# A change to a kernel

A Trainium2 kernel in raw Bass. Each change is traced through the code before it is run; then its result is given, and at the end why.

## The inputs

From the reference program:

~~~python
D_MODEL = 1024
BATCH = 1
SEQ = 256
DEPTH = 1
HEAD_DIM = 64
SWA_HEADS = 4
SWA_KV_HEADS = 2
SWA_WINDOW = 128
SWA_BLOCK = 128
MOBA_HEADS = 4
MOBA_BLOCK = 256
MOBA_TOPK = 3
MOBA_QCHUNK = 64
DN_HEADS = 4
DN_HEAD_DIM = 128
DN_CONV = 4
DN_CHUNK = 64
D_FF = 2816
FFN_CONV = 3
NORM_EPS = 1e-6
NEG_INF = -1e30
SWA_Q = SWA_HEADS * HEAD_DIM
SWA_KV = SWA_KV_HEADS * HEAD_DIM
MOBA_W = MOBA_HEADS * HEAD_DIM
DN_W = DN_HEADS * DN_HEAD_DIM
MIX_WIDTH = SWA_Q + MOBA_W + DN_W
IN_SPLIT_SIZES = (SWA_Q, SWA_KV, SWA_KV, MOBA_W, MOBA_W, MOBA_W, 3 * DN_W, DN_W, DN_HEADS, DN_HEADS)
IN_WIDTH = SWA_Q + 2 * SWA_KV + 3 * MOBA_W + 4 * DN_W + 2 * DN_HEADS
N_META = 16
CHUNK = 128
PAD = CHUNK - N_META
CONF_WIDTH = D_MODEL
CONF_KERNEL = 31
SSM_INNER = 2 * D_MODEL
SSM_HEAD_DIM = 64
SSM_HEADS = SSM_INNER // SSM_HEAD_DIM
SSM_GROUPS = 4
SSM_STATE = 128
SSM_CONV = 7
XBC_WIDTH = SSM_INNER + 2 * SSM_GROUPS * SSM_STATE
N_BRANCHES = 2
N_EXPERTS = 16
CAPACITY_FACTOR = 2
def setup_inputs(seed=0):
    out = dict(first_inputs(seed))
    for name, value in second_inputs(seed + 1).items():
        if name != "x":
            out[name + "_2"] = value
    return out
def setup_inputs(seed=0):
    import zlib
    import numpy as np
    out = dict(_drawn_inputs(seed))
    spreads = {}
    factors = {'ffn_conv_b': 2.843,
     'w_norm_mix_2': 4.709,
     'b_conf_dw_2': 5.786,
     'conf_ln_g_2': 8.0,
     'conf_ln_b_2': 8.0,
     'b_ssm_conv_2': 5.005,
     'ssm_d_2': 8.0,
     'w_ssm_norm_2': 6.922,
     'w_norm_ffn_2': 6.382,
     'w_norm_final_2': 2.951}
    for name, (base, spread) in spreads.items():
        noise = np.random.default_rng([zlib.crc32(name.encode()), seed]).standard_normal(out[name].shape)
        drawn = base * np.exp(spread * noise) if base else spread * noise
        out[name] = __import__('jax').numpy.asarray(drawn.astype(out[name].dtype))
    for name, factor in factors.items():
        out[name] = (out[name] * factor).astype(out[name].dtype)
    return out
~~~

## The kernel

This version passes the check below. Parts that the changes do not touch are left out, as marked.

~~~python
from contextlib import ExitStack
import concourse.bass as bass
from concourse import mybir
F32 = mybir.dt.float32
ALU = mybir.AluOpType
ACT = mybir.ActivationFunctionType
AX = mybir.AxisListType.X
P = 128
S = 256
META = 16
T = META + S
D = 1024
DC = D // P
PW = 256
# ... lines 15 to 17 left out
NH = 8
DNH = 4
DFF = 2816
FB = DFF // P
SH = 32
SG = 4
# ... lines 24 to 28 left out
SQ = {"x": 0, "qk": 4, "o": 5, "mix": 6, "h": 10, "ffn": 14, "h1": 18, "conf": 22}
# ... lines 30 to 45 left out
for _name, _count in [("w_in", 13), ("w_out", 4), ("w_up", 22), ("mid", 40), ("ssm_out", 8), ("w_out_2", 4)]:
    PANELS[_name] = _n
    _n += _count
PANELS_N = _n
# ... lines 50 to 63 stand in the diff
             "conf_ready": ("bd_ready", 2), "conv6": ("conv_ready", 1), "csig_ready": ("expG_read", 1),
             "dt_copied": ("gate_w", 1), "dt_done": ("ba_done", 1), "dt_exp": ("exps_ready", 2),
             "dt_ln": ("ez_ready", 1), "dt_neg": ("heads_copied", 2), "dt_w": ("kb_ready", 2),
             "dta_ready": ("mixed_ready", 1), "e_ready": ("Y_done", 14), "esig_ready": ("gate_exp", 1),
# ... lines 68 to 72 left out
             "ln_ready": ("silu_ready", 2), "m_ready": ("BT_ready", 14), "mean_done": ("kk_done", 2),
             "mean_read": ("vn1_ready", 1), "merged_ready": ("vtok_ready", 2), "oh_ready": ("oh_ready", 0),
             "oh_turned": ("kq_done", 2), "pads_ready": ("ffn_pad", 1), "parts_squared": ("LT_ready", 2),
# ... lines 76 to 86 stand in the diff
        after = {name: count for name, (_, count) in CONTINUES.items()}
        def ev(name):
            name = CONTINUES[name][0] if name in CONTINUES else name
            if name not in events:
                events[name] = ctx.enter_context(nc.semaphore(name))
            return events[name]
        arena = ctx.enter_context(nc.sbuf_tensor("arena", [P, 53000], F32))
        top = [0]
# ... lines 95 to 107 left out
        G = [psum[:, 4 + b, :] for b in range(4)]
        ident, m_gt, m_lt = cut(P), cut(P), cut(P)
# ... lines 110 to 122 left out
        dense = [cut(11 * PW) for _ in range(2)]
        hT = cut(DC, T)
        def pcol(name, i=0):
            return par[:, PAR[name] + i:PAR[name] + i + 1]
# ... lines 127 to 130 left out
        rs = cut(512)
# ... lines 132 to 141 left out
        bias = cut(NH, S)
# ... lines 143 to 150 left out
        top[0] = mark_at
        ex12 = cut(12 * S)
        attn_end = max(attn_end, top[0], mark_at + 17 * 4 * P)
        top[0] = attn_end
# ... lines 155 to 163 left out
        top[0] = mark_at
# ... lines 165 to 176 left out
        top[0] = mark1
# ... lines 178 to 184 left out
        top[0] = mark1
        cpad = cut(DC, T + 30)
        bcf = cpad.rearrange("p a b -> p (a b)")[:, 0:DC * T].rearrange("p (a b) -> p a b", a=DC)
        cc = cut(DC, T)
# ... lines 189 to 194 stand in the diff
        m_f1 = cut(8, 2 * P)
        m_b1 = cut(8, META + P)
        m_f2 = cut(8, P)
        m_b2 = cut(8, T)
        rbc = cut(2, 8, T)
        xf, xb = cut(3, 512), cut(3, 512)
# ... lines 201 to 203 left out
        mask_f0, mask_b0, d16 = cut(T), cut(META), cut(META)
        mask8 = cut(8)
        ct, nct = cut(2, 64), cut(2, 64)
        c0, nc0 = cut(8), cut(4)
        t16, tb0 = cut(2, META), cut(META)
        dts = cut(3, 2 * SH)
        rrow = cut(T)
        rep16 = cut(8, META)
# ... lines 212 to 225 stand in the diff
        scr = nc.dram_tensor("scr", [4, 2, 8, T], F32).ap()
        top[0] = upper
        ring = [cut(4096) for _ in range(3)]
# ... lines 229 to 244 left out
        top[0] = mark1 + 8192
# ... lines 246 to 248 left out
        top[0] = base_dense + 4096
# ... lines 250 to 264 left out
        copied = [ev(f"pair{k}_copied") for k in range(2)]
# ... lines 266 to 271 left out
        def _(sp):
# ... lines 273 to 275 left out
            def panel(at):
# ... lines 277 to 281 left out
            def panels(at, count):
# ... lines 283 to 287 left out
                base = n[0]
# ... lines 289 to 300 left out
            base = n[0]
# ... lines 302 to 340 left out
        def _(pool):
# ... lines 342 to 346 left out
            g.affine_select(ident, ident, pattern=[[-1, P]], compare_op=ALU.not_equal, fill=1.0,
                            base=0, channel_multiplier=1).then_inc(ev("ident_ready"), 1)
# ... lines 349 to 360 left out
            g.affine_select(bias, bias, pattern=[[0, NH], [-1, S]], compare_op=ALU.is_ge, fill=NEG,
                            base=P, channel_multiplier=1)
# ... lines 363 to 365 left out
            for lv in range(7):
# ... lines 367 to 369 left out
                g.affine_select(up, src, pattern=[[-2 * s, P // (2 * s)], [0, s]], compare_op=ALU.is_ge, fill=0.0,
                                base=0, channel_multiplier=1)
            g.drain()
            for lv in range(7):
                s = 1 << lv
                up = lvl[:, lv, :].rearrange("p (b h r) -> p b h r", h=2, r=s)[:, :, 1, :]
                last = g.affine_select(up, up, pattern=[[2 * s, P // (2 * s)], [0, s]], compare_op=ALU.is_gt, fill=0.0,
# ... lines 377 to 396 left out
        def _(pe):
# ... lines 398 to 435 left out
            def sum_parts(bank, src, chunks, width):
                for c in range(chunks):
                    ins = mm(bank[:, 0:width], ones, src[:, c, 0:width], start=c == 0, stop=c == chunks - 1)
                return ins
# ... lines 440 to 641 left out
            def panel(src):
                k, m = n[0] % 2, n[0] // 2
                pe.wait_ge(slot_loaded[k], 16 * (m + 1))
                pe.wait_ge(copied[k], m)
# ... lines 646 to 651 left out
            def mid_panels(kinds):
                for kind, _ in kinds:
                    if kind == "out":
                        pe.wait_ge(ev("conf_ready"), after["conf_ready"] + 1)
                    panel(cc if kind == "out" else uT)
# ... lines 657 to 688 stand in the diff
                ins.then_inc(ev("xt_done"), 1)
            def ssm_cb(g):
                q = gq[g % 2]
                for ck, lhs in enumerate((q[:, 4, L1], q[:, 4, L2], x0rep[:, 4, :])):
                    pe.wait_ge(ev("x_ready"), after["x_ready"] + 3 * g + ck + 1)
                    ins = mm(G[ck][:, 0:T], lhs, q[:, 5, :], start=True, stop=True)
                ins.then_inc(ev("cb_done"), 1)
            def ssm_y(g):
                pe.wait_ge(ev("m_ready"), after["m_ready"] + g + 1)
                for b in range(4):
# ... lines 699 to 707 left out
                    ins.then_inc(ev("y_done"), 1)
            def ssm_sum(g):
                pe.wait_ge(ev("ysq_ready"), after["ysq_ready"] + g + 1)
                sum_parts(G[3], gq[g % 2], 4, T).then_inc(ev("ssum_done"), 1)
            def out_half(i):
                g, j = SSM_OUT[i]
                k = n[0] % 2
                into = pair[(base + g) % 2]
                pe.wait_ge(slot_loaded[k], 16 * (n[0] // 2 + 1))
                if j == 0:
                    pe.wait_ge(copied[(base + g) % 2], (base + g) // 2 + (g // 2))
                pe.wait_ge(ev("yn_ready"), 2 * j + 2)
                for b in range(2):
                    for c in range(DC):
                        ins = mm(into[:, b, 0:T], slot8[k][:, c, b * P:(b + 1) * P], zT[:, 8 * j + c, :],
# ... lines 723 to 764 stand in the diff
            def turn_part(i):
                pe.wait_ge(ev("hpart_ready"), i + 1)
                if i % 2:
# ... lines 768 to 774 left out
            def logits(first, last):
                pe.wait_ge(ev("hsq_ready"), last // 2)
# ... lines 777 to 894 left out
        def _(act):
# ... lines 896 to 902 left out
            def copy_panels(count, dst):
                base = n[0]
# ... lines 905 to 916 left out
            def sigmoid_ln(tmp, x, name):
                A(tmp, x, ACT.Abs)
                act.drain()
                A(tmp, tmp, ACT.Exp, scale=-1.0)
                act.drain()
                A(tmp, tmp, ACT.Ln, bias=ones[0:tmp.shape[0], 0:1]).then_inc(ev(name + "_ln"), 1)
# ... lines 923 to 926 left out
            def norm_scale(i, bank, width, scale=1.0 / D):
                act.wait_ge(ev("sum_ready"), i)
                A(rs[:, 0:width], bank[:, 0:width], ACT.Ln, scale=scale, bias=eps_t)
                act.drain()
                A(rs[:, 0:width], rs[:, 0:width], ACT.Exp, scale=-0.5).then_inc(ev("rs_ready"), 1)
# ... lines 932 to 1029 left out
            base = n[0]
# ... lines 1031 to 1049 left out
            A(al_col, al_col, ACT.Exp).then_inc(ev("row_exp"), 1)
            act.wait_ge(ev("pads_ready"), after["pads_ready"] + 1)
            def copy_panel(d):
                k, m = n[0] % 2, n[0] // 2
                act.wait_ge(panel_done[k], m + 1)
                A(d, pair[k][:, :, 0:T], ACT.Copy).then_inc(copied[k], 1)
                n[0] += 1
            def copy_mid(kinds):
                for kind, j in kinds:
                    if kind == "xbc":
                        g, b = j // 3, 2 * (j % 3)
# ... lines 1061 to 1069 stand in the diff
            def conf_first_taps(x):
                act.wait_ge(ev("cpad_ready"), x + 1)
                for c in range(4 * x, 4 * x + 4):
                    ins = A(cc[:, c, :], cpad[:, c, 0:T], ACT.Identity, scale=pcol("conf_w", c), bias=pcol("conf_b", c))
                ins.then_inc(ev("ctap_ready"), 1)
            def glu_gate(x):
                return raw_cf[:, 8 * x:8 * x + 8, :].rearrange("p (c h) t -> p c h t", h=2)[:, :, 1, :]
            def arg_exp(tmp, name, count, done):
                act.wait_ge(ev(name + "_arg"), count)
                A(tmp, tmp, ACT.Exp).then_inc(ev(done), 1)
# ... lines 1080 to 1094 stand in the diff
            def own_decays(g):
                act.wait_ge(ev("e_ready"), after["e_ready"] + 2 * g + 1)
                A(m_f1[:, :, 0:P], m_f1[:, :, 0:P], ACT.Exp)
                A(m_b1[:, :, 0:META], m_b1[:, :, 0:META], ACT.Exp)
                act.wait_ge(ev("e_ready"), after["e_ready"] + 2 * g + 2)
                A(m_f2, m_f2, ACT.Exp).then_inc(ev("w_done"), 1)
                if g < 3:
                    act.wait_ge(ev("w_done"), after["w_done"] + g + 1)
                    load_rows(g + 1)
            def z_ln(g):
                sigmoid_ln(zt if g < 3 else zt_last, zT[:, 4 * g:4 * g + 4, :], "z")
            def squares(g):
                act.wait_ge(ev("yz_ready"), g + 1)
                A(gq[g % 2][:, 0:4, :], zT[:, 4 * g:4 * g + 4, :], ACT.Square).then_inc(ev("ysq_ready"), 1)
                act.drain()
                for c in range(4 * g, 4 * g + 4):
                    ins = A(zT[:, c, :], zT[:, c, :], ACT.Copy, scale=pcol("ssm_norm", c))
                ins.then_inc(ev("yn_ready"), 1)
            A(rep16[0:META, :, :], ident[0:META, 0:META].unsqueeze(1).to_broadcast([META, 8, META]), ACT.Copy)
            A(sel, ident[0:64, 0:64].unsqueeze(2).to_broadcast([64, 64, META]), ACT.Copy).then_inc(ev("rep_ready"), 1)
            act.wait_ge(ev("dt_done"), after["dt_done"] + 1)
            A(dtx, G[1][0:64, 0:T], ACT.Identity, bias=dt_col).then_inc(ev("dt_copied"), 1)
            act.wait_ge(ev("dt_neg"), after["dt_neg"] + 1)
# ... lines 1118 to 1206 stand in the diff
            A(rs[:, 0:T], ssum, ACT.Ln, scale=1.0 / (2 * D), bias=eps_t)
            act.drain()
            A(rs[:, 0:T], rs[:, 0:T], ACT.Exp, scale=-0.5).then_inc(ev("rs_ready"), 1)
            for i in range(4):
                act.wait_ge(ev("hpart_ready"), i + 1)
                A(sqm[:, 2 * i:2 * i + 2, :], hT[:, 2 * i:2 * i + 2, 0:META], ACT.Square).then_inc(ev("hsq_ready"), 1)
# ... lines 1213 to 1263 left out
        def _(dve):
            v = nc.vector
            TS, TT, STT, CP = v.tensor_scalar, v.tensor_tensor, v.scalar_tensor_tensor, v.tensor_copy
            MUL, ADD, SUB, MAX = ALU.mult, ALU.add, ALU.subtract, ALU.max
            def sigmoid_arg(tmp, x, name, count=1):
                dve.wait_ge(ev(name + "_ln"), count)
                STT(tmp, x, 0.0, tmp, ALU.min, SUB).then_inc(ev(name + "_arg"), 1)
            v.memset(eps_t, EPS).then_inc(ev("eps_ready"), 1)
            def normed(dst, src, name, width):
                for c in range(DC):
                    ins = STT(dst(c), src(c), pcol(name, c), rs[:, 0:width], MUL, MUL)
                return ins
# ... lines 1276 to 1456 left out
            base = 13 + 4
            with dve.Fori(0, 11) as i:
                for j in range(2):
                    dve.wait_ge(copied[(base + j) % 2], i + ((base + j) // 2 + 1))
                for tap in range(3):
                    for half, dst in enumerate((gx, ux)):
                        for b in range(2):
                            off = FB * half + b
# ... lines 1465 to 1510 left out
            STT(dtr, dtx, 0.0, dtw, MAX, ADD).then_inc(ev("dtr_ready"), 1)
# ... lines 1512 to 1514 left out
            v.tensor_tensor_scan(rrow[0:64, :], full_row, dta, 0.0, MUL, ADD)
            dve.drain()
            TT(rrow[32:64, :], dta[32:64, :], rrow[32:64, :], SUB).then_inc(ev("rows_ready"), 1)
# ... lines 1518 to 1535 stand in the diff
                dve.wait_ge(ev("glu_exp"), after["glu_exp"] + x + 1)
                TT(cpad[:, 4 * x:4 * x + 4, 15:15 + T], glu(x)[:, :, 0, :], glu_t, MUL).then_inc(ev("cpad_ready"), 1)
            def silu(g):
# ... lines 1539 to 1557 stand in the diff
                    v.tensor_reduce(c0[:, 2 * g:2 * g + 2], t16, AX, ADD)
                    dve.drain()
                    TS(tb0, bank[:, T:T + n0], c0[:, 2 * g + 1:2 * g + 2], None, SUB)
                    TS(nc0[:, g:g + 1], c0[:, 2 * g:2 * g + 1], -1.0, None, MUL)
                    dve.drain()
                    STT(w0[:, g, 0:n0], bank[:, 0:n0], c0[:, 2 * g:2 * g + 1], tb0, SUB, ALU.min).then_inc(ev("c0_ready"), 1)
                    dve.drain()
            def scaled(dst, bank, ck, off):
                wt = dts[:, ck, off:off + 8].unsqueeze(2).to_broadcast([P, 8, 64])
# ... lines 1567 to 1577 stand in the diff
                TT(cb_f2, G[1][:, L2], m_le, MUL)
# ... lines 1579 to 1602 stand in the diff
                dve.wait_ge(ev("w_done"), after["w_done"] + g + 1)
                TT(m_b1[:, :, n0:n0 + P], m_f1[:, :, 0:P], over(cb_b1[:, n0:n0 + P], P), MUL)
                TT(m_b1[:, :, 0:n0], m_b1[:, :, 0:n0], over(cb_b1[:, 0:n0], n0), MUL)
# ... lines 1606 to 1611 left out
                dve.nop().then_inc(ev("m_ready"), 1)
            def ssm_out(g):
                for b in range(4):
                    dve.wait_ge(ev("y_done"), after["y_done"] + 4 * g + b + 1)
                    STT(gq[g % 2][:, b, :], gq[g % 2][:, b, :], d_col[:, 4 * g + b:4 * g + b + 1], G[b][:, 0:T], MUL,
                        ADD).then_inc(ev("y_read"), 1)
            def z_silu(g, tmp):
                zg = zT[:, 4 * g:4 * g + 4, :]
                dve.wait_ge(ev("z_exp"), after["z_exp"] + g + 1)
                TT(zg, zg, tmp, MUL)
            def gated(g):
                zg = zT[:, 4 * g:4 * g + 4, :]
                dve.drain()
# ... lines 1625 to 1678 stand in the diff
            TT(ssum, ssum, G[3][:, 0:T], ADD).then_inc(ev("ssum_ready"), 1)
            dve.wait_ge(ev("gsig_ready"), after["gsig_ready"] + 2)
            dve.wait_ge(ev("rs_ready"), 7)
            TT(gts[:, DC:2 * DC, :], gts[:, DC:2 * DC, :], rs[:, 0:T].unsqueeze(1).to_broadcast([P, DC, T]), MUL)
            base = 47 + len(MID)
            last_of = {SSM_OUT[i][0]: base + i for i in range(8)}
            for i in range(4):
                dve.drain()
                at = last_of[i]
                dve.wait_ge(panel_done[at % 2], at // 2 + 1)
                src = pair[(base + i) % 2]
                part = gts[:, DC + 2 * i:DC + 2 * i + 2, :]
                TT(part, part, src[:, :, 0:T], MUL).then_inc(copied[(base + i) % 2], 2)
# ... lines 1692 to 1790 left out
def blocks_of(w, first, last):
    import numpy as np
    w = np.asarray(w)[:, first:last]
    rows, cols = w.shape
    v = w.reshape(rows // P, P, cols // PW, PW).transpose(2, 1, 0, 3)
    return v.reshape(cols // PW, P, (rows // P) * PW)
def laid_out(inputs):
# ... lines 1798 to 1804 left out
    xbc = [block(4096 + P * b) for g in range(SG) for b in (4 * g, 4 * g + 1, 4 * g + 2, 4 * g + 3, 16 + g, 20 + g)]
    conf = [block(h * D + P * c) for c in range(DC) for h in range(2)]
# ... lines 1807 to 1853 left out
~~~

## The check

Each version is built for the chip and then run in the instruction-level simulator with its race detector on. The run must end, and the outputs must be finite and agree with the reference within bounds. A version can fail by a data race, a semaphore race, a deadlock, NaN or inf, wrong values, a read of memory that it has not written, or a refusal by the build. The simulator fills memory that was never written with NaN and refuses most reads of bytes that still belong to an earlier tile.

## Change 1, to the kernel above

~~~diff
--- before.py
+++ after.py
@@ -50,14 +50,16 @@
 def _run(kind, first, last):
     return [(kind, j) for j in range(first, last)]
 MID_OPEN = _run("xbc", 0, 3) + _run("conf", 0, 4)
-MID_A = [_run("z", 0, 2) + _run("xbc", 3, 6) + _run("conf", 4, 8) + _run("z", 2, 3),
-         _run("xbc", 6, 9) + _run("gate", 3, 8) + _run("z", 4, 6),
-         _run("out", 0, 3),
-         []]
-MID_B = [_run("z", 3, 4) + _run("gate", 0, 3),
-         _run("xbc", 9, 12) + _run("z", 6, 8),
-         _run("out", 3, 4)]
-MID = MID_OPEN + MID_A[0] + MID_B[0] + MID_A[1] + MID_B[1] + MID_A[2] + MID_B[2] + MID_A[3]
+MID_A = [_run("xbc", 3, 6) + _run("z", 0, 1),
+         _run("xbc", 6, 9) + _run("z", 2, 3),
+         _run("xbc", 9, 12) + _run("z", 4, 5),
+         _run("gate", 5, 7)]
+MID_B = [_run("z", 1, 2) + _run("conf", 4, 8),
+         _run("z", 3, 4) + _run("gate", 0, 4),
+         _run("z", 5, 8) + _run("gate", 4, 5),
+         _run("gate", 7, 8) + _run("out", 0, 4)]
+MID = MID_OPEN + [panel for g in range(SG) for panel in MID_A[g] + MID_B[g]]
+TAPS = [(0, 14, 12, 36), (8, 20, 12, 49), (8, 20, 12, 49)]
 SSM_OUT = [(0, 0), (1, 0), (0, 1), (1, 1), (2, 0), (2, 1), (3, 0), (3, 1)]
 CONTINUES = {"aff_ready": ("X_ready", 12), "aff_turned": ("PX_done", 12), "c0_ready": ("rn_sum", 4),
              "cb_done": ("bB_done", 2), "centred": ("ba_copied", 1), "conf_conv": ("ba_ready", 1),
@@ -76,11 +78,11 @@
              "pos_turned": ("o_done", 2), "rfin_ready": ("rn_ready", 1), "row_exp": ("ro_ln", 2),
              "rows_ready": ("st1_done", 1), "rst_ready": ("gsum_done", 1), "scattered": ("scattered", 0),
              "sig6": ("ro_ready", 1), "ss_ready": ("q_ready", 1), "ssum_done": ("probsT_done", 6),
-             "tap_ready": ("tok_copied", 4), "w0_ready": ("st1_copied", 1), "w_done": ("dec_read", 2),
-             "x0_ready": ("Y_copied", 14), "x_ready": ("PT_done", 14), "xg_ready": ("u_copied", 2),
-             "xg_turned": ("rhs_ready", 1), "xt_copied": ("XT_ready", 14), "xt_done": ("ro_sum", 2),
-             "y_done": ("scores_done", 2), "y_read": ("ex12_ready", 2), "ysq_ready": ("aT_ready", 2),
-             "z_exp": ("gate_ln", 1)}
+             "ssum_read": ("gate_w", 1), "tap_ready": ("tok_copied", 4), "w0_ready": ("st1_copied", 1),
+             "w_done": ("dec_read", 2), "x0_ready": ("Y_copied", 14), "x_ready": ("PT_done", 14),
+             "xg_ready": ("u_copied", 2), "xg_turned": ("rhs_ready", 1), "xt_copied": ("XT_ready", 14),
+             "xt_done": ("ro_sum", 2), "y_done": ("scores_done", 2), "y_read": ("ex12_ready", 2),
+             "ysq_ready": ("aT_ready", 2), "z_exp": ("gate_ln", 1)}
 def two_blocks(nc, a, out):
     with ExitStack() as ctx:
         events = {}
@@ -189,6 +191,7 @@
         raw_cf = cut(16, T)
         gts = raw_cf
         zT = cut(16, T)
+        xraw_all = arena[:, top[0]:top[0] + 12 * (T + 6)]
         xraw = [cut(6, T + 6) for _ in range(2)]
         gq = [cut(6, T) for _ in range(2)]
         upper = top[0]
@@ -212,14 +215,14 @@
         ssum = cut(T)
         assert top[0] <= 53000
         flat = lambda ap: ap.rearrange("p a b -> p (a b)")
-        x0rep = flat(m_b1)[:, 0:5 * P].rearrange("p (a b) -> p a b", a=5)
-        zt = flat(m_f1)[:, 0:4 * T].rearrange("p (a b) -> p a b", a=4)
-        conf_t = m_b2
+        x0rep = dense[0][:, DC * PW:DC * PW + 5 * P].rearrange("p (a b) -> p a b", a=5)
+        zt = flat(xf)[:, 0:4 * T].rearrange("p (a b) -> p a b", a=4)
+        conf_t = xraw_all[:, 0:DC * T].rearrange("p (a b) -> p a b", a=DC)
         glu_t = cc[:, 4:8, :]
         sel = flat(m_f1)[0:64, 0:64 * META].rearrange("p (a b) -> p a b", a=64)
         dtx, dte, dtw, dta, dtr, eq, full_row = [m_b2[0:64, k, :] for k in range(7)]
         dtrep = flat(m_f2)[0:64, 0:P].rearrange("p (r s) -> p r s", r=8)
-        zt_last = flat(xraw[0])[:, 0:4 * T].rearrange("p (a b) -> p a b", a=4)
+        zt_last = xraw_all[:, DC * T:(DC + 4) * T].rearrange("p (a b) -> p a b", a=4)
         gate_t = sq
         mo = cc
         six = sq.rearrange("p a b -> p (a b)")[:, 0:6 * T].rearrange("p (a b) -> p a b", a=6)
@@ -657,32 +660,33 @@
             n0 = META
             L1, L2 = slice(META, META + P), slice(META + P, T)
             def meta_rows():
+                at = T + n0
                 pe.wait_ge(ev("rows_ready"), after["rows_ready"] + 1)
-                nc.tensor.transpose(G[2][:, 0:64], rrow[0:64, L1], ident[0:64, 0:64])
-                nc.tensor.transpose(G[2][:, 64:128], rrow[0:64, L2], ident[0:64, 0:64])
-                nc.tensor.transpose(G[2][:, 128:192], dtr[:, L1], ident[0:64, 0:64])
-                nc.tensor.transpose(G[2][:, 192:256], dtr[:, L2], ident[0:64, 0:64])
+                nc.tensor.transpose(G[0][:, at:at + 64], rrow[0:64, L1], ident[0:64, 0:64])
+                nc.tensor.transpose(G[0][:, at + 64:at + 128], rrow[0:64, L2], ident[0:64, 0:64])
+                nc.tensor.transpose(G[1][:, at:at + 64], dtr[:, L1], ident[0:64, 0:64])
+                nc.tensor.transpose(G[1][:, at + 64:at + 128], dtr[:, L2], ident[0:64, 0:64])
                 pe.wait_ge(ev("rep_ready"), 2)
-                mm(G[2][:, 256:320], flat(dtrep), ident[0:64, 0:64], start=True, stop=True)
+                mm(G[3][:, at:at + 64], flat(dtrep), ident[0:64, 0:64], start=True, stop=True)
                 r16 = flat(rep16)[0:n0, :]
                 for k, m in enumerate((m_le, m_ge, ident)):
-                    ins = mm(G[2][:, 320 + k * n0:320 + (k + 1) * n0], r16, m[0:n0, 0:n0], start=True, stop=True)
-                ins.then_inc(ev("cols_done"), 1)
+                    mm(G[3][:, at + 64 + k * n0:at + 64 + (k + 1) * n0], r16, m[0:n0, 0:n0], start=True, stop=True)
                 for g, bank in enumerate((G[0], G[1], G[3], G[2])):
-                    if g == 3:
-                        pe.wait_ge(ev("cols_copied"), 1)
                     mm(bank[:, 0:T], flat(sel[:, 8 * g:8 * g + 8, :]), rrow[0:64, :], start=True, stop=True)
-                    mm(bank[:, T:T + n0], flat(sel[:, 32 + 8 * g:40 + 8 * g, :]), rrow[0:64, 0:n0], start=True,
-                       stop=True).then_inc(ev("meta_done"), 1)
-            def ssm_turn(g):
+                    ins = mm(bank[:, T:T + n0], flat(sel[:, 32 + 8 * g:40 + 8 * g, :]), rrow[0:64, 0:n0], start=True, stop=True)
+                ins.then_inc(ev("meta_done"), 1)
+            def turn_x(g):
                 q = gq[g % 2]
                 pe.wait_ge(ev("g6_ready"), after["g6_ready"] + g + 1)
                 if g == 0:
                     pe.wait_ge(ev("w0_ready"), after["w0_ready"] + SG)
+                else:
+                    pe.wait_ge(ev("y_read"), after["y_read"] + 4 * g)
                 for ck, at in ((0, L1), (1, L2)):
                     for b in range(4):
                         ins = nc.tensor.transpose(G[ck][:, b * P:(b + 1) * P], q[:, b, at], ident)
                     ins.then_inc(ev("xt_done"), 1)
+            def turn_x0(g):
                 pe.wait_ge(ev("x0_ready"), after["x0_ready"] + g + 1)
                 for b in range(4):
                     ins = mm(G[2][:, b * P:(b + 1) * P], x0rep[:, b, :], ident, start=True, stop=True)
@@ -723,42 +727,38 @@
                                  start=j == 0 and c == 0, stop=j == 1 and c == DC - 1)
                 ins.then_inc(panel_done[k], 1)
                 n[0] += 1
-            mid_panels(MID_OPEN[0:3])
+            mid_panels(MID_OPEN[0:2])
             meta_rows()
-            mid_panels(MID_OPEN[3:])
+            mid_panels(MID_OPEN[2:])
             for g in range(SG):
-                ssm_turn(g)
                 if g == 3:
-                    base = n[0]
-                    out_half(0)
-                else:
-                    mid_panels(MID_A[g][0:1])
-                if g in (1, 3):
+                    pe.wait_ge(ev("conf_conv"), after["conf_conv"] + 1)
+                    pe.wait_ge(ev("y_read"), after["y_read"] + 4 * g)
+                    sum_parts(G[2], cc, DC, T).then_inc(ev("mean_done"), 1)
+                turn_x(g)
+                mid_panels(MID_A[g][0:1])
+                if g == 3:
                     ssm_sum(g - 1)
+                    pe.wait_ge(ev("mean_read"), after["mean_read"] + 1)
+                turn_x0(g)
+                if g < 3:
+                    mid_panels(MID_A[g][1:2])
+                    if g:
+                        ssm_sum(g - 1)
                 ssm_cb(g)
-                mid_panels(MID_A[g][1:])
-                if g == 1:
-                    pe.wait_ge(ev("conf_conv"), after["conf_conv"] + 1)
-                    sum_parts(G[3], cc, DC, T).then_inc(ev("mean_done"), 1)
-                    pe.wait_ge(ev("mean_read"), after["mean_read"] + 1)
                 if g == 3:
-                    out_half(1)
+                    mid_panels(MID_A[g][1:2])
+                    pe.wait_ge(ev("sq_ready"), SQ["conf"] + 1)
+                    pe.wait_ge(ev("ssum_read"), after["ssum_read"] + 3)
+                    sum_parts(G[3], conf_t, DC, T).then_inc(ev("sum_ready"), 1)
+                    pe.wait_ge(ev("rs_ready"), 6)
+                mid_panels(MID_A[g][2:])
                 ssm_y(g)
-                if g < 3:
-                    mid_panels(MID_B[g][0:2])
-                    if g == 1:
-                        pe.wait_ge(ev("sq_ready"), SQ["conf"] + 1)
-                        pe.wait_ge(ev("y_read"), after["y_read"] + 8)
-                        sum_parts(G[0], conf_t, DC, T).then_inc(ev("sum_ready"), 1)
-                    mid_panels(MID_B[g][2:4])
-                    if g == 1:
-                        ssm_sum(1)
-                    mid_panels(MID_B[g][4:])
-            for i in range(2, 5):
-                out_half(i)
-                if i == 2:
-                    ssm_sum(3)
-            for i in range(5, 8):
+                mid_panels(MID_B[g])
+            base = n[0]
+            out_half(0)
+            ssm_sum(3)
+            for i in range(1, 8):
                 out_half(i)
             pe.wait_ge(ev("merged_ready"), after["merged_ready"] + 4)
             lgT_bank, ms_bank, lg_bank = pair[n[0] % 2][:, 1, :], pair[n[0] % 2][:, 0, :], pair[(n[0] + 1) % 2][:, 0, :]
@@ -1061,9 +1061,10 @@
                         copy_panel(xraw[g % 2][:, b:b + 2, 3:3 + T])
                     else:
                         copy_panel({"conf": raw_cf, "z": zT, "gate": gts, "out": bcf}[kind][:, 2 * j:2 * j + 2, :])
-            def first_taps(g):
+            def first_taps(g, blocks):
                 act.drain()
-                for b, blk in enumerate((4 * g, 4 * g + 1, 4 * g + 2, 4 * g + 3, g + 16, g + 20)):
+                for b in blocks:
+                    blk = 4 * g + b if b < 4 else 12 + g + 4 * (b - 3)
                     ins = A(gq[g % 2][:, b, :], xraw[g % 2][:, b, 0:T], ACT.Identity, scale=pcol("ssm_w", blk),
                             bias=pcol("ssm_b", blk))
                 ins.then_inc(ev("tap_ready"), 1)
@@ -1080,15 +1081,15 @@
             def load_rows(g):
                 act.dma_start(flat(rbc.rearrange("p a b c -> p a (b c)")),
                               scr[g].rearrange("(o a) b c -> o (a b c)", o=1).to_broadcast([P, 2 * 8 * T])).then_inc(ev("rbc_loaded"), 16)
-            def cross_decays(g):
+            def first_rows(g):
                 act.wait_ge(ev("g6_ready"), after["g6_ready"] + g + 1)
                 A(x0rep.rearrange("p b (r s) -> p b r s", r=8),
                   gq[g % 2][:, 0:5, 0:META].unsqueeze(2).to_broadcast([P, 5, 8, META]), ACT.Copy).then_inc(ev("x0_ready"), 1)
+            def cross_forward(g):
                 act.wait_ge(ev("rbc_loaded"), 16 * (g + 1))
-                if g == 2:
-                    act.wait_ge(ev("conf_ready"), after["conf_ready"] + 1)
                 for h in range(8):
                     A(m_f1[:, h, P:2 * P], rbc[:, 0, h, META + P:T], ACT.Exp, bias=nct[:, 0, 8 * g + h:8 * g + h + 1])
+            def cross_backward(g):
                 for h in range(8):
                     A(m_b2[:, h, 0:META + P], rbc[:, 1, h, 0:META + P], ACT.Exp,
                       bias=nct[:, 1, 32 + 8 * g + h:33 + 8 * g + h])
@@ -1118,89 +1119,84 @@
             A(dte, dte, ACT.Exp).then_inc(ev("dt_exp"), 1)
             act.wait_ge(ev("dt_w"), after["dt_w"] + 1)
             A(dtw, dtw, ACT.Ln).then_inc(ev("dt_ln"), 1)
-            copy_mid(MID_OPEN[0:2])
+            copy_mid(MID_OPEN[0:1])
             act.wait_ge(ev("dtr_ready"), 1)
             A(dtrep, dtr[:, 0:META].unsqueeze(1).to_broadcast([64, 8, META]), ACT.Copy).then_inc(ev("rep_ready"), 1)
             act.wait_ge(ev("rows_ready"), after["rows_ready"] + 1)
             for x in range(2):
                 act.dma_start(scr[:, x], rrow[32 * x:32 * x + 32, :]).then_inc(ev("scr_done"), 16)
-            copy_mid(MID_OPEN[2:3])
-            first_taps(0)
+            copy_mid(MID_OPEN[1:2])
+            first_taps(0, range(4))
             act.wait_ge(ev("scr_done"), 32)
             load_rows(0)
-            copy_mid(MID_OPEN[3:5])
+            copy_mid(MID_OPEN[2:3])
+            first_taps(0, range(4, 6))
+            copy_mid(MID_OPEN[3:4])
             act.wait_ge(ev("conv6"), after["conv6"] + 1)
             sigmoid_ln(six, gq[0], "group")
-            copy_mid(MID_OPEN[5:6])
+            copy_mid(MID_OPEN[4:5])
             arg_exp(six, "group", 1, "sig6")
             for g, bank in enumerate((G[0], G[1], G[3], G[2])):
                 act.wait_ge(ev("c0_ready"), after["c0_ready"] + g + 1)
                 A(w0[:, g, META:T], bank[:, META:T], ACT.Exp, bias=nc0[:, g:g + 1])
                 A(w0[:, g, 0:META], w0[:, g, 0:META], ACT.Exp).then_inc(ev("w0_ready"), 1)
-            copy_mid(MID_OPEN[6:7])
-            act.drain()
-            sigmoid_ln(glu_t, glu_gate(0), "glu")
+            copy_mid(MID_OPEN[5:7])
             for g in range(SG):
-                cross_decays(g)
-                if g == 0:
-                    arg_exp(glu_t, "glu", 1, "glu_exp")
-                copy_mid(MID_A[g][0:2])
+                first_rows(g)
                 if g < 2:
-                    conf_first_taps(g)
+                    act.drain()
+                    sigmoid_ln(glu_t, glu_gate(g), "glu")
+                cross_forward(g)
                 if g == 3:
+                    act.wait_ge(ev("centred"), after["centred"] + 1)
+                    A(conf_t, cc, ACT.Square).then_inc(ev("sq_ready"), 1)
+                copy_mid(MID_A[g][0:1])
+                cross_backward(g)
+                own_decays(g)
+                if g < 2:
+                    arg_exp(glu_t, "glu", g + 1, "glu_exp")
+                if g:
+                    squares(g - 1)
+                copy_mid(MID_A[g][1:2])
+                if g < 3:
+                    if g < 2:
+                        conf_first_taps(g)
+                    if g:
+                        act.wait_ge(ev("ssum_done"), after["ssum_done"] + g)
+                    first_taps(g + 1, range(4))
+                    copy_mid(MID_A[g][2:3])
+                    first_taps(g + 1, range(4, 6))
+                    copy_mid(MID_A[g][3:4])
+                    act.wait_ge(ev("conv6"), after["conv6"] + g + 2)
+                    sigmoid_ln(six, gq[(g + 1) % 2], "group")
+                    copy_mid(MID_B[g][0:1])
+                    act.wait_ge(ev("y_done"), after["y_done"] + 4 * g + 4)
+                    act.drain()
+                    z_ln(g)
+                    arg_exp(six, "group", g + 2, "sig6")
+                    copy_mid(MID_B[g][1:3])
+                    arg_exp(zt, "z", g + 1, "z_exp")
+                    copy_mid(MID_B[g][3:])
+                else:
+                    norm_scale(6, G[3], T)
                     z_ln(3)
-                own_decays(g)
-                if g == 3:
+                    act.wait_ge(ev("conf_scaled"), 1)
+                    for c in range(DC):
+                        A(cc[:, c, :], cc[:, c, :], ACT.Identity, bias=pcol("ln_b", c))
+                    act.drain()
+                    sigmoid_ln(conf_t, cc, "conf")
+                    arg_exp(zt_last, "z", 4, "z_exp")
+                    copy_mid(MID_B[g][0:1])
+                    arg_exp(conf_t, "conf", 1, "csig_ready")
                     sigmoid_ln(gate_t, gts[:, 0:DC, :], "gates")
-                    act.wait_ge(ev("z_arg"), 4)
-                    A(zt_last, zt_last, ACT.Exp).then_inc(ev("z_exp"), 1)
+                    squares(3)
+                    copy_mid(MID_B[g][1:2])
                     act.wait_ge(ev("gates_arg"), 1)
                     A(gts[:, 0:DC, :], gate_t, ACT.Exp).then_inc(ev("gsig_ready"), 1)
                     act.drain()
+                    copy_mid(MID_B[g][2:3])
                     sigmoid_ln(gate_t, gts[:, DC:2 * DC, :], "gates")
-                    n[0] += 2
-                else:
-                    at = {0: 5, 1: 3}.get(g)
-                    if at:
-                        copy_mid(MID_A[g][2:at])
-                        first_taps(g + 1)
-                        copy_mid(MID_A[g][at:])
-                    else:
-                        copy_mid(MID_A[g][2:])
-                    act.wait_ge(ev("y_done"), after["y_done"] + 4 * g + 4)
-                    z_ln(g)
-                    if g == 1:
-                        act.wait_ge(ev("centred"), after["centred"] + 1)
-                        A(conf_t, cc, ACT.Square).then_inc(ev("sq_ready"), 1)
-                    copy_mid(MID_B[g][0:1])
-                    if g == 0:
-                        sigmoid_ln(glu_t, glu_gate(1), "glu")
-                    arg_exp(zt, "z", g + 1, "z_exp")
-                    copy_mid(MID_B[g][1:2])
-                    if g == 1:
-                        norm_scale(6, G[0], T)
-                    act.wait_ge(ev("conv6"), after["conv6"] + g + 2)
-                    sigmoid_ln(six, gq[(g + 1) % 2], "group")
-                    squares(g)
-                    if g == 0:
-                        arg_exp(glu_t, "glu", 2, "glu_exp")
-                    if g == 1:
-                        act.wait_ge(ev("conf_scaled"), 1)
-                        for c in range(DC):
-                            A(cc[:, c, :], cc[:, c, :], ACT.Identity, bias=pcol("ln_b", c))
-                        act.drain()
-                    arg_exp(six, "group", g + 2, "sig6")
-                    if g == 1:
-                        sigmoid_ln(conf_t, cc, "conf")
-                    copy_mid(MID_B[g][2:3])
-                    if g == 1:
-                        copy_mid(MID_B[g][3:4])
-                        arg_exp(conf_t, "conf", 1, "csig_ready")
-                        copy_mid(MID_B[g][4:])
-                        first_taps(3)
-                    else:
-                        copy_mid(MID_B[g][3:])
-            squares(3)
+                    copy_mid(MID_B[g][3:])
             act.wait_ge(ev("gates_arg"), 2)
             A(gts[:, DC:2 * DC, :], gate_t, ACT.Exp).then_inc(ev("gsig_ready"), 1)
             act.wait_ge(ev("ssum_ready"), 1)
@@ -1518,18 +1514,23 @@
             bank_of = (G[0], G[1], G[3], G[2])
             n0 = META
             L1, L2 = slice(META, META + P), slice(META + P, T)
-            def conv6(g, taps):
-                for tap in taps:
-                    for b, blk in enumerate((4 * g, 4 * g + 1, 4 * g + 2, 4 * g + 3, g + 16, g + 20)):
-                        STT(gq[g % 2][:, b, :], xraw[g % 2][:, b, tap:tap + T], pcol("ssm_w", blk + 24 * tap),
-                            gq[g % 2][:, b, :], MUL, ADD)
+            def conv6(g, blocks=range(6)):
+                for tap in range(1, 7):
+                    for b in blocks:
+                        blk = 4 * g + b if b < 4 else 12 + g + 4 * (b - 3)
+                        ins = STT(gq[g % 2][:, b, :], xraw[g % 2][:, b, tap:tap + T], pcol("ssm_w", blk + 24 * tap),
+                                  gq[g % 2][:, b, :], MUL, ADD)
                     dve.drain()
-            def conf_taps(x):
-                dve.wait_ge(ev("ctap_ready"), x + 1)
-                for tap in range(1, 31):
-                    for c in range(4 * x, 4 * x + 4):
-                        STT(cc[:, c, :], cpad[:, c, tap:tap + T], pcol("conf_w", tap * DC + c), cc[:, c, :], MUL, ADD)
-                    dve.drain()
+            taps_done = [0]
+            def conf_taps(count):
+                for at in range(taps_done[0], taps_done[0] + count):
+                    x, tap, c = at // 120, 1 + at % 120 // 4, 4 * (at // 120) + at % 4
+                    if at % 120 == 0:
+                        dve.wait_ge(ev("ctap_ready"), x + 1)
+                    STT(cc[:, c, :], cpad[:, c, tap:tap + T], pcol("conf_w", tap * DC + c), cc[:, c, :], MUL, ADD)
+                    if at % 4 == 3:
+                        dve.drain()
+                taps_done[0] += count
             def glu(x):
                 return raw_cf[:, 8 * x:8 * x + 8, :].rearrange("p (c h) t -> p c h t", h=2)
             def glu_mul(x):
@@ -1539,19 +1540,19 @@
                 dve.wait_ge(ev("sig6"), after["sig6"] + g + 1)
                 TT(gq[g % 2], gq[g % 2], six, MUL).then_inc(ev("g6_ready"), 1)
             def meta_tables():
-                dve.wait_ge(ev("cols_done"), 1)
-                CP(dts[:, 1:3, :], G[2][:, 128:256].rearrange("p (a b) -> p a b", a=2))
-                TT(dts[:, 0, :].rearrange("p (a b) -> p a b", a=8), G[2][:, 256:320].rearrange("p (a b) -> p a b", a=8),
+                at = T + n0
+                dve.wait_ge(ev("meta_done"), 1)
+                CP(dts[:, 1:3, :], G[1][:, at:at + 128].rearrange("p (a b) -> p a b", a=2))
+                TT(dts[:, 0, :].rearrange("p (a b) -> p a b", a=8), G[3][:, at:at + 64].rearrange("p (a b) -> p a b", a=8),
                    mask8.unsqueeze(1).to_broadcast([P, 8, 8]), MUL)
-                cols = G[2][:, 0:128].rearrange("p (a b) -> p a b", a=2)
+                cols = G[0][:, at:at + 128].rearrange("p (a b) -> p a b", a=2)
                 CP(ct, cols)
                 TS(nct, cols, -1.0, None, MUL)
-                CP(mask_f0[:, 0:n0], G[2][:, 320:320 + n0])
-                CP(mask_b0, G[2][:, 320 + n0:320 + 2 * n0])
-                CP(d16, G[2][:, 320 + 2 * n0:320 + 3 * n0]).then_inc(ev("cols_copied"), 1)
+                CP(mask_f0[:, 0:n0], G[3][:, at + 64:at + 64 + n0])
+                CP(mask_b0, G[3][:, at + 64 + n0:at + 64 + 2 * n0])
+                CP(d16, G[3][:, at + 64 + 2 * n0:at + 64 + 3 * n0])
                 dve.drain()
                 for g, bank in enumerate(bank_of):
-                    dve.wait_ge(ev("meta_done"), g + 1)
                     TT(t16[:, 0, :], bank[:, 0:n0], d16, MUL)
                     TT(t16[:, 1, :], bank[:, T:T + n0], d16, MUL)
                     dve.drain()
@@ -1567,11 +1568,22 @@
                 return TT(dst[:, ck, :].rearrange("p (h c) -> p h c", h=8), bank.rearrange("p (h c) -> p h c", h=8), wt, MUL)
             def over(row, width):
                 return row.unsqueeze(1).to_broadcast([P, 8, width])
-            def ssm_in(g):
-                for at, ck in enumerate((1, 2, 0)):
-                    dve.wait_ge(ev("xt_done"), after["xt_done"] + 3 * g + at + 1)
-                    scaled(xf, G[at], ck, 8 * g)
-                    scaled(xb, G[at], ck, 32 + 8 * g).then_inc(ev("x_ready"), 1)
+            def ssm_x(g, at):
+                ck = (1, 2, 0)[at]
+                dve.wait_ge(ev("xt_done"), after["xt_done"] + 3 * g + at + 1)
+                scaled(xf, G[at], ck, 8 * g)
+                scaled(xb, G[at], ck, 32 + 8 * g).then_inc(ev("x_ready"), 1)
+            def ssm_e(g):
+                dve.wait_ge(ev("rbc_loaded"), 16 * (g + 1))
+                col = lambda ck, off, width: ct[:, ck, off + 8 * g:off + 8 * g + 8].unsqueeze(2).to_broadcast([P, 8, width])
+                TT(m_f1[:, :, 0:P], rbc[:, 0, :, L1], col(0, 0, P), SUB)
+                TT(m_b1, rbc[:, 1, :, 0:n0 + P], col(0, 32, n0 + P), SUB)
+                TT(m_f2, rbc[:, 0, :, L2], col(1, 0, P), SUB)
+                TT(m_b2[:, :, L2], rbc[:, 1, :, L2], col(1, 32, P), SUB)
+                dve.drain()
+                TT(m_f1[:, :, 0:P], m_f1[:, :, 0:P], m_b1[:, :, n0:n0 + P], ALU.min).then_inc(ev("e_ready"), 1)
+                TT(m_f2, m_f2, m_b2[:, :, L2], ALU.min).then_inc(ev("e_ready"), 1)
+            def ssm_cbm(g):
                 dve.wait_ge(ev("cb_done"), after["cb_done"] + g + 1)
                 TT(cb_f1, G[0][:, n0:T], mask_f, MUL)
                 TT(cb_b1, G[0][:, 0:n0 + P], mask_b[:, P:], MUL)
@@ -1579,24 +1591,17 @@
                 TT(cb_b2, G[1][:, 0:T], mask_b, MUL)
                 TT(cb_f0, G[2][:, 0:T], mask_f0, MUL)
                 TT(cb_b0, G[2][:, 0:n0], mask_b0, MUL)
-                if g:
-                    dve.wait_ge(ev("ssum_done"), after["ssum_done"] + g)
-                    if g == 1:
-                        CP(ssum, G[3][:, 0:T])
-                    else:
-                        TT(ssum, ssum, G[3][:, 0:T], ADD)
-                dve.wait_ge(ev("rbc_loaded"), 16 * (g + 1))
+            def add_sum(g):
+                dve.wait_ge(ev("ssum_done"), after["ssum_done"] + g + 1)
                 if g == 0:
-                    sigmoid_arg(glu_t, glu(0)[:, :, 1, :], "glu", 1)
-                    glu_mul(0)
-                col = lambda ck, off, width: ct[:, ck, off + 8 * g:off + 8 * g + 8].unsqueeze(2).to_broadcast([P, 8, width])
-                TT(m_f1[:, :, 0:P], rbc[:, 0, :, L1], col(0, 0, P), SUB)
-                TT(m_b1, rbc[:, 1, :, 0:n0 + P], col(0, 32, n0 + P), SUB)
-                TT(m_f2, rbc[:, 0, :, L2], col(1, 0, P), SUB)
-                TT(m_b2[:, :, L2], rbc[:, 1, :, L2], col(1, 32, P), SUB)
-                dve.drain()
-                TT(m_f1[:, :, 0:P], m_f1[:, :, 0:P], m_b1[:, :, n0:n0 + P], ALU.min).then_inc(ev("e_ready"), 1)
-                TT(m_f2, m_f2, m_b2[:, :, L2], ALU.min).then_inc(ev("e_ready"), 1)
+                    CP(ssum, G[3][:, 0:T]).then_inc(ev("ssum_read"), 1)
+                else:
+                    TT(ssum, ssum, G[3][:, 0:T], ADD).then_inc(ev("ssum_read"), 1)
+            def centre():
+                dve.wait_ge(ev("mean_done"), after["mean_done"] + 1)
+                TS(rs[:, 0:T], G[2][:, 0:T], 1.0 / D, None, MUL).then_inc(ev("mean_read"), 1)
+                dve.drain()
+                TT(cc, cc, rs[:, 0:T].unsqueeze(1).to_broadcast([P, DC, T]), SUB).then_inc(ev("centred"), 1)
             def ssm_m(g):
                 TT(m_f0, w0[:, g, :], cb_f0, MUL)
                 TT(m_b0, w0[:, g, 0:n0], cb_b0, MUL)
@@ -1625,54 +1630,64 @@
                 TT(zg, zg, gq[g % 2][:, 0:4, :], MUL).then_inc(ev("yz_ready"), 1)
             dve.wait_ge(ev("pads_ready"), after["pads_ready"] + 1)
             dve.wait_ge(ev("tap_ready"), after["tap_ready"] + 1)
-            conv6(0, range(1, 7))
+            conv6(0, range(4))
+            dve.wait_ge(ev("tap_ready"), after["tap_ready"] + 2)
+            conv6(0, range(4, 6))
             dve.nop().then_inc(ev("conv6"), 1)
             meta_tables()
             sigmoid_arg(six, gq[0], "group", 1)
             silu(0)
             for g in range(SG):
-                ssm_in(g)
+                ssm_x(g, 0)
+                ssm_x(g, 1)
+                if g == 3:
+                    centre()
+                ssm_e(g)
+                if g == 3:
+                    add_sum(g - 1)
+                ssm_x(g, 2)
                 if g < 2:
-                    conf_taps(g)
-                if g == 1:
-                    dve.nop().then_inc(ev("conf_conv"), 1)
-                if g == 3:
-                    sigmoid_arg(zt_last, zT[:, 12:16, :], "z", 4)
-                    sigmoid_arg(gate_t, gts[:, 0:DC, :], "gates", 1)
+                    sigmoid_arg(glu_t, glu(g)[:, :, 1, :], "glu", g + 1)
+                if g < 3:
+                    conf_taps(TAPS[g][0])
+                if g < 2:
+                    glu_mul(g)
+                if g in (1, 2):
+                    add_sum(g - 1)
+                ssm_cbm(g)
+                dve.drain()
                 ssm_m(g)
                 if g == 3:
-                    z_silu(3, zt_last)
-                    ssm_out(3)
-                    gated(3)
                     break
-                if g == 1:
-                    dve.wait_ge(ev("mean_done"), after["mean_done"] + 1)
-                    TS(rs[:, 0:T], G[3][:, 0:T], 1.0 / D, None, MUL).then_inc(ev("mean_read"), 1)
-                    dve.drain()
-                    TT(cc, cc, rs[:, 0:T].unsqueeze(1).to_broadcast([P, DC, T]), SUB).then_inc(ev("centred"), 1)
-                dve.wait_ge(ev("tap_ready"), after["tap_ready"] + g + 2)
-                conv6(g + 1, range(1, 4))
+                dve.wait_ge(ev("tap_ready"), after["tap_ready"] + 2 * g + 4)
+                conv6(g + 1)
+                dve.nop().then_inc(ev("conv6"), 1)
                 ssm_out(g)
+                conf_taps(TAPS[g][1])
+                sigmoid_arg(six, gq[(g + 1) % 2], "group", g + 2)
+                conf_taps(TAPS[g][2])
+                silu(g + 1)
                 sigmoid_arg(zt, zT[:, 4 * g:4 * g + 4, :], "z", g + 1)
-                conv6(g + 1, range(4, 7))
-                dve.nop().then_inc(ev("conv6"), 1)
+                conf_taps(TAPS[g][3])
+                if g == 2:
+                    assert taps_done[0] == 240
+                    dve.nop().then_inc(ev("conf_conv"), 1)
                 z_silu(g, zt)
                 gated(g)
-                if g == 0:
-                    sigmoid_arg(glu_t, glu(1)[:, :, 1, :], "glu", 2)
-                if g == 1:
-                    dve.wait_ge(ev("rs_ready"), 6)
-                    dve.drain()
-                    normed(lambda c: cc[:, c, :], lambda c: cc[:, c, :], "ln_g", T).then_inc(ev("conf_scaled"), 1)
-                sigmoid_arg(six, gq[(g + 1) % 2], "group", g + 2)
-                if g == 0:
-                    glu_mul(1)
-                silu(g + 1)
-                if g == 1:
-                    sigmoid_arg(conf_t, cc, "conf")
-                    dve.wait_ge(ev("csig_ready"), after["csig_ready"] + 1)
-                    TT(cc, cc, conf_t, MUL).then_inc(ev("conf_ready"), 1)
+            dve.wait_ge(ev("rs_ready"), 6)
+            dve.drain()
+            normed(lambda c: cc[:, c, :], lambda c: cc[:, c, :], "ln_g", T).then_inc(ev("conf_scaled"), 1)
+            sigmoid_arg(zt_last, zT[:, 12:16, :], "z", 4)
+            ssm_out(3)
+            z_silu(3, zt_last)
+            gated(3)
+            sigmoid_arg(conf_t, cc, "conf")
+            dve.wait_ge(ev("csig_ready"), after["csig_ready"] + 1)
+            TT(cc, cc, conf_t, MUL).then_inc(ev("conf_ready"), 1)
+            sigmoid_arg(gate_t, gts[:, 0:DC, :], "gates", 1)
             sigmoid_arg(gate_t, gts[:, DC:2 * DC, :], "gates", 2)
+            for last in (45 + len(MID), 46 + len(MID)):
+                dve.wait_ge(copied[last % 2], last // 2 + 1)
             dve.wait_ge(ev("gsig_ready"), after["gsig_ready"] + 1)
             TT(bcf, bcf, gts[:, 0:DC, :], MUL)
             dve.wait_ge(ev("ssum_done"), after["ssum_done"] + SG)
~~~

### Trace

1. Hunks in order.
- `MID_*`/`TAPS`: order of the 40 mid panels, and the conformer tap counts.
- `CONTINUES`: new `ssum_read` on `gate_w` from 1.
- Aliases: `xraw_all`; `x0rep` to the tail of `dense[0]`; `zt` to `xf`; `conf_t` and `zt_last` to `xraw_all`.
- PE: `meta_rows` columns moved to the upper part of G[0], G[1], G[3]; `ssm_turn` split; schedule rewritten.
- ACT: `first_taps` split, `cross_decays` split in three, schedule rewritten, `n[0] += 2` dropped.
- DVE: `conv6` by blocks, `conf_taps` by count, `ssm_in` split, `centre`, `add_sum`, schedule rewritten, new `copied` waits.

2. Panels. Open 7, then 4+5, 4+5, 4+4, 2+5: 40 in all. xbc 0–11, conf 0–7, z 0–7, gate 0–7 and out 0–3 each occur once. PE `base` is 47+40 = 87, as in DVE's unchanged `base = 47 + len(MID)`. `out_half(0)` wants `copied[1] >= 43`; panels 1,3,…,85 give 43. The half with g=1 wants `copied[0] >= 44`; 0,…,86 give 44. ACT's counter now ends at 87 instead of 89, the same parity; any later use would be in left-out lines.

3. Taps. 62 + 89 + 89 = 240, matching the assert. Index 120 falls in g=1's last piece (102 to 150), where `ctap_ready` 2 is awaited; ACT runs `conf_first_taps(1)` earlier in g=1. Two taps on one c always have the `at % 4 == 3` drain between them.

4. Alias sizes, T = 272. `xraw_all` has 12·278 = 3336 columns; `conf_t` ends at 2176 and `zt_last` at 3264. `zt` needs 1088 of `xf`'s 1536. `x0rep` occupies 2048–2688 of 2816 in `dense[0]`, above an eight-chunk slot of 2048. Mid panels and `out_half` use 8 chunks; the loader's lines are left out, but `slot8[k][:, c, ...]` reads only 8.

5. Alias lifetimes. Can `conf_t` overwrite live `xraw`? ACT squares after `centred`, and DVE reaches `centre()` after `conv6(3)`, the last reader. `zt`: `z_ln(g)` follows `y_done` 4g+4, so PE has finished with `xf`; DVE reads it in `z_silu(g, zt)` before `ssm_x(g+1, 0)` rewrites it. `x0rep` for g+1 waits for `g6_ready`, which `silu(g+1)` raises after `ssm_cbm(g)` waited for `cb_done`; PE's reads are over.

6. `meta_rows`. at = 288: G[0] and G[1] reach 416, G[3] reaches 400, all within 512. Row matmuls fill 0–287, so columns are disjoint. Later `start=True` clears bits but, by the Trainium skill's PSUM page, not data, and nothing here accumulates. `meta_done` follows all writes; DVE waits for 1. ACT reads bank g after `c0_ready` g+1 while DVE is on another bank. `rep_ready` 2 needs only `MID_OPEN[0:1]` copied, while PE runs two panels before waiting; no cycle. `turn_x(0)` waits for four `w0_ready`, after all bank reads.

7. First taps. ACT raises `tap_ready` twice a group: DVE waits 1, 2, then 2g+4 = 4, 6, 8. For b=4, blk = 16+g; for b=5, 20+g, as before. Blocks 0–3 come from two copied xbc panels, 4–5 from the third. Reuse of `gq[(g+1)%2]` at g=1 is behind `ssum_done` 1, at g=2 behind 2: the squares of g-1 have been summed.

8. Is `ssum_read` counted correctly? `"dt_copied": ("gate_w", 1)` already continues the same semaphore. `gate_w` is therefore 2 before `add_sum(0)`, then 3, 4, 5. PE waits for after+3 = 4, which the second `add_sum` reaches, so this wait does not itself cover `add_sum(2)`'s read of G[3]. Does anything else? Before it PE runs `ssm_cb(3)`, whose ck=2 wait is `x_ready` 3·3+2+1 = 12. That increment is on `scaled(xb, ...)` in `ssm_x(3, 2)`, and DVE issues `add_sum(g - 1)` before `ssm_x(g, 2)`. The PSUM page gives VectorE as strict FIFO, and the VectorE page has the next op wait for the pipe to empty, so the G[3] read precedes it. At PE's wait the value is already 5. The earlier `dt_copied` wait for 2 lies before any `add_sum` in DVE's chain. The miscount weakens a wait that is redundant.

9. g=0 progress. PE: `turn_x(0)`, xbc3, `turn_x0(0)`, xbc4, `ssm_cb(0)`, xbc5, z0, `ssm_y(0)`. ACT: `first_rows(0)`, glu ln, `cross_forward`, copy xbc3, `cross_backward`, `own_decays` (needs `e_ready`, which DVE raises after two `ssm_x`), glu exp (needs `glu_arg`, after `ssm_x(0, 2)`, which needs only `turn_x0`). Then the xbc4 copy and `conf_first_taps(0)`, whose `cpad_ready` comes from `glu_mul(0)`. DVE's `ssm_m` needs `w_done`, already given. Nothing circular.

10. g=1, g=2. PE's `ssm_sum(0)` needs `squares(0)`, which ACT does before copying `MID_A[1][1]`; PE only ran that one panel ahead. `add_sum(0)` precedes `ssm_cbm`, and PE has issued the sum before `ssm_cb(1)`. `ssm_y(1)`'s write to G[3] waits for `m_ready`, later than `add_sum`. On z: z2/z3 are copied before `z_ln(1)`, z4/z5 before `z_ln(2)`, z6/z7 before g=3.

11. `gts` is `raw_cf`. Gates 0–3 fill chunks 0–7 in `MID_B[1]`, after ACT waited for `cpad_ready` 1 and 2, so both `glu_mul` reads are over. Gate 4 writes chunks 8 and 9 in g=2. `glu_t` is `cc[:, 4:8]`; taps 62–69 at g=1 touch `cc[:, 0:4]` only, and `conf_first_taps(1)` follows `cpad_ready` 2.

12. Decay tables. `load_rows(g+1)` follows ACT's own row exps plus `e_ready` and `w_done`, so both readers of `rbc` are done. `cross_backward` writes `m_b2` columns 0–143, `ssm_e` 144–271. Both engines have waited for `y_done` of g-1 by then. `dtx…full_row` and `sel` die at `meta_done`, ahead of `c0_ready`.

13. g=3. The mean into G[2] waits for `conf_conv` and 12 `y_read`; `centre()` raises `mean_read`, awaited before `turn_x0(3)` writes G[2]. ACT waits for `centred` before copying gate5; DVE needs just `turn_x(3)` and the mean, both earlier on PE. `ssm_sum(2)` awaits `squares(2)`, reached by ACT after `own_decays(3)`. Then the conf sum goes to G[3], `norm_scale` reads it, and PE waits for `rs_ready` 6 before `ssm_y(3)`. `rs` is rewritten only after `centred`.

14. Tail. DVE: `conf_scaled`, z arg 4, `ssm_out(3)`, `gated(3)`, conf arg, `conf_ready`. ACT's matching order is `z_ln(3)`, conf ln, `z_exp`, copy gate7, conf exp. PE issues gate7 before blocking on `conf_ready`. `bcf` overlays `cpad`, whose last tap precedes `conf_conv`. Does `TT(bcf, bcf, ...)` run before the out copies? `gsig_ready` 1 now precedes the last of them, but the added waits, `copied[1] >= 43` and `copied[0] >= 44`, cover panels 85 and 86; ACT copies in order.

15. No failure was found. The riskiest access is PE's conf sum into G[3] behind the miscounted `ssum_read`; `pe.wait_ge(ev("x_ready"), after["x_ready"] + 3 * g + ck + 1)` in `ssm_cb(3)` closes it. Residual doubt lies in left-out lines: other uses of `gate_w`, ACT's later `n[0]`, and the slot loader. A pass is forecast.

Verdict before the run: it passes the check (chance of passing: 82 in 100).

### Result

The version passed the check. It also gave the right result on a Trainium2 chip.

## Why change 1 passed

A near version failed with a data race:

~~~text
RaceCondition: Single-core race (core 0)
READ(arena) without proper synchronization with prior op WRITE(arena) which is Activation instruction #271, but this READ is only synchronized with Activation instructions through #269.
Prior Instruction I-6140 : ACT Activation wait:S[panel_done0]>=30 out=[dt.float32@arena_set+24453:[[53000, 128], [1, 544]]] in=[dt.float32@psum_set:[[4096, 128], [512, 2], [1, 272]], 0, 1, 0] func=ActivationFunctionType.Copy  update:S[pair0_copied]++1
[cut]
~~~

From that version to this one:

~~~diff
--- before.py
+++ after.py
@@ -1172,4 +1172,5 @@
                     copy_mid(MID_B[g][0:1])
                     act.wait_ge(ev("y_done"), after["y_done"] + 4 * g + 4)
+                    act.drain()
                     z_ln(g)
                     arg_exp(six, "group", g + 2, "sig6")
~~~

The change puts a panel copy directly in front of its own reader on ScalarE. After `copy_mid(MID_B[g][0:1])` comes `z_ln(g)`, and `MID_B` starts with `z` panel 1, 3 or 5 for g = 0, 1, 2. Each writes half of `zT[:, 4 * g:4 * g + 4, :]`, which `z_ln` reads through `sigmoid_ln`. In the old order the copy immediately before `z_ln(g)` never wrote bytes that it reads: `z` 2 came just before `z_ln(0)` and `z` 5 just before `z_ln(1)`, each a panel of the next group, and `out` 2 just before `z_ln(2)`.

The line that keeps this right is `act.drain()` before `z_ln(g)`. The near version differs only in lacking it. Its message names an ACT Copy of 544 columns from a pair bank into `arena`, waiting `panel_done0` >= 30, which is panel 58. The middle panels start at 47, so this is the twelfth entry of `MID`, `z` panel 1, the copy just before `z_ln(0)`. The reader is likely the `ACT.Abs` in `sigmoid_ln`; the message does not print it.

The deciding rule comes from the message together with the one-line repair: issue order on one engine does not synchronize a read with that engine's earlier write. The `y_done` wait between them concerns the tensor engine's matmuls, not this copy. The groups g = 1 and 2 have the same pattern; the message names only the first.

The trace in hindsight. The forecast was right, but the trace never reached the real risk. Step 10 says "z2/z3 are copied before `z_ln(1)`, z4/z5 before `z_ln(2)`" and stops at issue order on ScalarE; `act.drain()` is not mentioned, and step 15 names the `ssum_read` wait as riskiest instead.

One false wording: step 8, "the VectorE page has the next op wait for the pipe to empty"; that page adds that a next op that is not held starts earlier. The order it supports was not flagged in the run.

The panel counts (40, 87, 43, 44), taps (62 + 89 + 89 = 240) and column sums recount correctly. The doubts left on unseen lines, the loader, ScalarE's later `n[0]` and other uses of `gate_w`, caused no failure in this run.

To carry over. When a reorder puts a ScalarE write immediately before a ScalarE read of the same SBUF bytes, look for an `act.drain()` or a wait on that write's own semaphore between them; a wait on another engine's semaphore need not cover it.
